# ScalarE side of the dense-gate stage: the block loop that evacuates and spills gates, and the semaphore target of the pieces split ahead

A Trainium2 kernel in raw Bass, reviewed for correctness before it was run.

## The reference

~~~python
import jax, jax.numpy as jnp
from jax import lax
import numpy as np
D_MODEL = 1024
BATCH = 1
SEQ = 512
DEPTH = 2
GRID_W = 64
N_FOURIER_GROUPS = 4
FOURIER_GROUP_DIM = 128
D_FOURIER = N_FOURIER_GROUPS * FOURIER_GROUP_DIM
N_Q_HEADS = 8
N_KV_HEADS = 2
HEAD_DIM = 64
D_ATTN = N_Q_HEADS * HEAD_DIM
D_KV = N_KV_HEADS * HEAD_DIM
ROPE_AXIS_DIM = HEAD_DIM // 2
ROPE_THETA = 10000.0
Q_BLOCK = 128
D_GATE = D_MODEL
SPLITS = [D_FOURIER,
          D_FOURIER + D_ATTN,
          D_FOURIER + D_ATTN + D_KV,
          D_FOURIER + D_ATTN + 2 * D_KV,
          D_FOURIER + D_ATTN + 2 * D_KV + D_GATE]
D_IN_PROJ = D_FOURIER + D_ATTN + 2 * D_KV + 2 * D_GATE
PEER_HEADS = 8
PEER_N_KEYS = 128
PEER_N_EXPERTS = PEER_N_KEYS * PEER_N_KEYS
PEER_TOPK = 16
PEER_QUERY_DIM = 256
PEER_HALF = PEER_QUERY_DIM // 2
PEER_TOKEN_BLOCK = 128
DEEPNORM_ALPHA = (2.0 * DEPTH) ** 0.25
DEEPNORM_BETA = (8.0 * DEPTH) ** -0.25
LN_EPS = 1e-5
RMS_EPS = 1e-6
kernel_name = "hybrid_fnet_gqa_peer_deepnorm_encoder"
def layer_norm(x, g, b):
    xf = x.astype(jnp.float32)
    mu = jnp.mean(xf, axis=-1, keepdims=True)
    xc = xf - mu
    var = jnp.mean(xc * xc, axis=-1, keepdims=True)
    return (xc * lax.rsqrt(var + LN_EPS) * g + b).astype(x.dtype)
def rms_norm(x, g):
    xf = x.astype(jnp.float32)
    ms = jnp.mean(xf * xf, axis=-1, keepdims=True)
    return (xf * lax.rsqrt(ms + RMS_EPS) * g).astype(x.dtype)
def axial_rope_tables(seq_len, dtype):
    rows = seq_len // GRID_W
    row_id = jnp.repeat(jnp.arange(rows, dtype=jnp.float32), GRID_W)
    col_id = jnp.tile(jnp.arange(GRID_W, dtype=jnp.float32), rows)
    inv_freq = 1.0 / (ROPE_THETA ** (jnp.arange(0, ROPE_AXIS_DIM, 2, dtype=jnp.float32) / ROPE_AXIS_DIM))
    ang_r = row_id[:, None] * inv_freq[None, :]
    ang_c = col_id[:, None] * inv_freq[None, :]
    ang = jnp.concatenate([ang_r, ang_r, ang_c, ang_c], axis=-1)
    return jnp.cos(ang).astype(dtype), jnp.sin(ang).astype(dtype)
def apply_axial_rope(x, cos, sin):
    xr = x.reshape(*x.shape[:-1], 2, 2, ROPE_AXIS_DIM // 2)
    rot = jnp.concatenate([-xr[..., 1:2, :], xr[..., 0:1, :]], axis=-2).reshape(x.shape)
    return x * cos[None, :, None, :] + rot * sin[None, :, None, :]
def fourier_mix(xf):
    b, s, _ = xf.shape
    xg = xf.reshape(b, s, N_FOURIER_GROUPS, FOURIER_GROUP_DIM).astype(jnp.float32)
    y = jnp.fft.fft2(xg, axes=(1, 3), norm="ortho").real
    return y.reshape(b, s, D_FOURIER).astype(xf.dtype)
def block_attention(q, k, v):
    b, s = q.shape[:2]
    nblk = s // Q_BLOCK
    grp = N_Q_HEADS // N_KV_HEADS
    qb = q.reshape(b, nblk, Q_BLOCK, N_KV_HEADS, grp, HEAD_DIM).transpose(1, 0, 3, 4, 2, 5)
    kt = k.transpose(0, 2, 1, 3)
    vt = v.transpose(0, 2, 1, 3)
    scale = HEAD_DIM ** -0.5
    def one_block(qblk):
        sc = jnp.einsum('bkgqd,bksd->bkgqs', qblk, kt).astype(jnp.float32) * scale
        p = jax.nn.softmax(sc, axis=-1)
        return jnp.einsum('bkgqs,bksd->bkgqd', p.astype(vt.dtype), vt)
    o = lax.map(one_block, qb)
    return o.transpose(1, 0, 4, 2, 3, 5).reshape(b, s, D_ATTN)
def peer_ffn(x, w_query, sub_keys, u_tab, v_tab):
    b, s, d = x.shape
    xt = x.reshape((b * s) // PEER_TOKEN_BLOCK, PEER_TOKEN_BLOCK, d)
    def one_block(xc):
        q = (xc @ w_query).reshape(-1, PEER_HEADS, 2, PEER_HALF)
        s1 = jnp.einsum('thd,hkd->thk', q[:, :, 0], sub_keys[:, 0]).astype(jnp.float32)
        s2 = jnp.einsum('thd,hkd->thk', q[:, :, 1], sub_keys[:, 1]).astype(jnp.float32)
        v1, i1 = lax.top_k(s1, PEER_TOPK)
        v2, i2 = lax.top_k(s2, PEER_TOPK)
        cand = (v1[..., :, None] + v2[..., None, :]).reshape(*v1.shape[:-1], PEER_TOPK * PEER_TOPK)
        cidx = (i1[..., :, None] * PEER_N_KEYS + i2[..., None, :]).reshape(*i1.shape[:-1], PEER_TOPK * PEER_TOPK)
        sv, pos = lax.top_k(cand, PEER_TOPK)
        eidx = jnp.take_along_axis(cidx, pos, axis=-1)
        gate = jax.nn.softmax(sv, axis=-1)
        u = u_tab[eidx]
        act = jax.nn.gelu(jnp.einsum('thkd,td->thk', u, xc), approximate=False)
        w = gate.astype(act.dtype) * act
        vv = v_tab[eidx]
        return jnp.einsum('thk,thkd->td', w, vv)
    return lax.map(one_block, xt).reshape(b, s, d)
def setup_inputs(seed: int = 0) -> dict:
    key = jax.random.key(seed)
    ks = jax.random.split(key, 20)
    nrm = jax.random.normal
    f32 = jnp.float32
    x = nrm(ks[0], (BATCH, SEQ, D_MODEL), f32)
    ln0_g = 1.0 + 0.02 * nrm(ks[1], (D_MODEL,), f32)
    ln0_b = 0.02 * nrm(ks[2], (D_MODEL,), f32)
    w_in = nrm(ks[3], (DEPTH, D_MODEL, D_IN_PROJ), f32) * D_MODEL ** -0.5
    b_gate = 0.01 * nrm(ks[4], (DEPTH, 2, D_MODEL), f32)
    q_norm_g = 1.0 + 0.02 * nrm(ks[5], (DEPTH, HEAD_DIM), f32)
    k_norm_g = 1.0 + 0.02 * nrm(ks[6], (DEPTH, HEAD_DIM), f32)
    w_branch_fourier = nrm(ks[7], (DEPTH, D_FOURIER, D_MODEL), f32) * D_FOURIER ** -0.5
    w_branch_attn = nrm(ks[8], (DEPTH, D_ATTN, D_MODEL), f32) * D_ATTN ** -0.5
    w_out = nrm(ks[9], (DEPTH, D_MODEL, D_MODEL), f32) * (DEEPNORM_BETA * D_MODEL ** -0.5)
    ln1_g = 1.0 + 0.02 * nrm(ks[10], (DEPTH, D_MODEL), f32)
    ln1_b = 0.02 * nrm(ks[11], (DEPTH, D_MODEL), f32)
    peer_w_query = nrm(ks[12], (DEPTH, D_MODEL, PEER_HEADS * PEER_QUERY_DIM), f32) * D_MODEL ** -0.5
    peer_sub_keys = nrm(ks[13], (DEPTH, PEER_HEADS, 2, PEER_N_KEYS, PEER_HALF), f32) * PEER_HALF ** -0.5
    peer_u = nrm(ks[14], (DEPTH, PEER_N_EXPERTS, D_MODEL), f32) * D_MODEL ** -0.5
    peer_v = nrm(ks[15], (DEPTH, PEER_N_EXPERTS, D_MODEL), f32) * (DEEPNORM_BETA * PEER_HEADS ** -0.5)
    ln2_g = 1.0 + 0.02 * nrm(ks[16], (DEPTH, D_MODEL), f32)
    ln2_b = 0.02 * nrm(ks[17], (DEPTH, D_MODEL), f32)
    return {"x": x, "ln0_g": ln0_g, "ln0_b": ln0_b, "w_in": w_in, "b_gate": b_gate,
            "q_norm_g": q_norm_g, "k_norm_g": k_norm_g,
            "w_branch_fourier": w_branch_fourier, "w_branch_attn": w_branch_attn,
            "w_out": w_out, "ln1_g": ln1_g, "ln1_b": ln1_b,
            "peer_w_query": peer_w_query, "peer_sub_keys": peer_sub_keys,
            "peer_u": peer_u, "peer_v": peer_v, "ln2_g": ln2_g, "ln2_b": ln2_b}
def reference(x, ln0_g, ln0_b, w_in, b_gate, q_norm_g, k_norm_g, w_branch_fourier,
              w_branch_attn, w_out, ln1_g, ln1_b, peer_w_query, peer_sub_keys,
              peer_u, peer_v, ln2_g, ln2_b):
    b, s, _ = x.shape
    x = layer_norm(x, ln0_g, ln0_b)
    cos, sin = axial_rope_tables(s, x.dtype)
    for l in range(DEPTH):
        h = x @ w_in[l]
        xf, q, k, v, g_f, g_a = jnp.split(h, SPLITS, axis=-1)
        y_f = fourier_mix(xf) @ w_branch_fourier[l]
        q = apply_axial_rope(rms_norm(q.reshape(b, s, N_Q_HEADS, HEAD_DIM), q_norm_g[l]), cos, sin)
        k = apply_axial_rope(rms_norm(k.reshape(b, s, N_KV_HEADS, HEAD_DIM), k_norm_g[l]), cos, sin)
        v = v.reshape(b, s, N_KV_HEADS, HEAD_DIM)
        y_a = block_attention(q, k, v) @ w_branch_attn[l]
        mixed = jax.nn.sigmoid(g_f + b_gate[l, 0]) * y_f + jax.nn.sigmoid(g_a + b_gate[l, 1]) * y_a
        x = layer_norm(DEEPNORM_ALPHA * x + mixed @ w_out[l], ln1_g[l], ln1_b[l])
        y_p = peer_ffn(x, peer_w_query[l], peer_sub_keys[l], peer_u[l], peer_v[l])
        x = layer_norm(DEEPNORM_ALPHA * x + y_p, ln2_g[l], ln2_b[l])
    return x
_drawn_inputs = setup_inputs
def setup_inputs(seed=0):
    import zlib
    import numpy as np
    out = dict(_drawn_inputs(seed))
    spreads = {}
    factors = {'b_gate': 8.0, 'q_norm_g': 8.0, 'k_norm_g': 8.0}
    for name, (base, spread) in spreads.items():
        noise = np.random.default_rng([zlib.crc32(name.encode()), seed]).standard_normal(out[name].shape)
        drawn = base * np.exp(spread * noise) if base else spread * noise
        out[name] = __import__('jax').numpy.asarray(drawn.astype(out[name].dtype))
    for name, factor in factors.items():
        out[name] = (out[name] * factor).astype(out[name].dtype)
    return out
~~~

## The kernel before

This version passed the check below.

Parts that the change does not touch are left out, as marked.

~~~python
from contextlib import ExitStack
import concourse.bass as bass
from concourse import mybir
F32 = mybir.dt.float32
F32R = mybir.dt.float32r
F16 = mybir.dt.float16
U32 = mybir.dt.uint32
ALU = mybir.AluOpType
ACT = mybir.ActivationFunctionType
AX_X = mybir.AxisListType.X
P = 128
S, D, DEPTH = 512, 1024, 2
TB, KD = S // P, D // P
GROUPS = 4
HEADS, KV_HEADS, HD = 8, 2, 64
PAIRS = HEADS // KV_HEADS
NORMED = HEADS + KV_HEADS
QKV = (HEADS + 2 * KV_HEADS) * HD
RH, KEYS, TOPK = 8, 128, 16
ALPHA = (2.0 * DEPTH) ** 0.25
LN_EPS, RMS_EPS = 1e-5, 1e-6
SCALE = float(HD) ** -0.5
LOWEST = -3.0e38
GATE_SCALE = 2.0 ** 15
PIECE = 2048
LANDINGS, SPLITS = 2, 2
CG = 4
HOTS = 4
NG = KEYS // CG
P_Q, P_XF, P_KV, P_DFT = 0, 2, 4, 5
P_GF, P_WF, P_GA, P_WA, P_OUT = 6, 10, 12, 16, 18
P_QUERY, P_TAB = 22, 30
NP = P_TAB + 4 * NG
EG = 16
E_BEFORE = 16
E_WITHIN = 2 * EG - E_BEFORE
KEYS_BESIDE = [0, 2]
E_EXP = 6
A_FIRST, A_PIECES = P_TAB + 4, E_BEFORE - 2 + E_WITHIN
assert A_FIRST % 2 == 0 and A_PIECES % 2 == 0
W_FIRST = 4
assert E_WITHIN == 2 * (S // 64)
BLOCK_ORDER = [(0, 0), (1, 0), (0, 1), (1, 1), (2, 0), (3, 0), (2, 1), (3, 1)]
P_VA = P_TAB + 2 * EG
P_UV = P_VA + 2 * (EG - 1)
V_LAST = NP - 2
assert P_UV + 4 * (NG - EG) == V_LAST and EG % 2 == 0 and NP % 2 == 0
SG = NG - EG - 1
S_UP = P_TAB + 2 * EG
S_FIRST = S_UP + 2
S_DOWN = S_FIRST + 2 * SG
S_LAST = S_DOWN + 2 * EG
NS = S_LAST + 2
assert SG % 2 == 1 and NS == NP - 2 * SG and A_FIRST + A_PIECES == S_FIRST
P1, P2, P3, P5, P4, P7, P6 = range(7)
SEVEN = [P1, P2, P3, P5, P4, P7, P6]
UNIT_SLOT = [2, 3, 0, 1, 0, 1, 2]
UNIT_BLOCK = [(0, 0), (1, 0), (1, 1), (0, 0), (1, 0), (0, 1), (1, 1)]
A11, A12, A22 = range(3)
S1, S2, S3, S4 = range(4)
UNIT_RAW = {P1: A11, P2: A12, P4: A22}
UNIT_SUM = {P3: S4, P5: S1, P7: S3, P6: S2}
HALF = S // 2
NCOS = HALF + 2
T_MID, T_SIN = 2 * NCOS, 3 * NCOS
C_IDENT, C_IOTA, C_DFT, C_COS, C_SIN = 0, 128, 256, 512, 768
N_CONST = 1024
# ... lines 68 to 84 left out
def build(nc, x, stream, keys, ln0, ln1, ln2, qk_gain, gate_bias, consts, out):
    ctx = ExitStack()
    with ctx:
        def sb(name, shape, dt=F32):
            return ctx.enter_context(nc.sbuf_tensor(name, shape, dt))
        def sem(name):
            return ctx.enter_context(nc.semaphore(name))
        def tally(name, pre, per):
            return Tally(sem(name), pre, per)
        X = sb("X", [P, TB, D])
# ... lines 95 to 99 left out
        C = sb("C", [P, N_CONST])
        LNP = sb("LNP", [P, 2, D])
        QKG = sb("QKG", [P, 2, HD])
        GB = sb("GB", [P, 2, KD])
# ... lines 104 to 148 left out
        PT = [overlay(f"PT{i}", kib, [P, TB, S]) for i, kib in enumerate((58, 66, 24))]
# ... lines 150 to 195 left out
        bank = [ctx.enter_context(nc.psum_tensor(f"bank{i}", [P, S], F32)) for i in range(8)]
        early_acts = nc.dram_tensor("early_acts", [EG * CG, P, S], F32, kind="Internal").ap()
        dense = nc.dram_tensor("dense_gates", [NG, P, S, CG], F32, kind="Internal").ap()
        landed = [sem(f"landed{i}") for i in range(LANDINGS)]
        high_part = tally("high_part", 0, 2 * (NS - A_PIECES - 2 * SG))
        high_within = tally("high_within", 0, 2 * A_PIECES)
        split = tally("split", 0, 2 * NS)
        used = tally("used", 0, NS)
        x_in = [sem(f"x_in{tb}") for tb in range(TB)]
        const_in = sem("const_in")
# ... lines 206 to 300 left out
        FILL = [("gf", m) for m in range(KD)] + [("wf", m) for m in range(KD)] + [("ga", m) for m in range(KD)]
        FILL_LEN = {"gf": KD, "wf": GROUPS, "ga": KD}
        FILL_DFT, FILL_Q, FILL_QK, FILL_FIRST, FILL_LAST, FILL_TURNED, FILL_VALUES = 10, 12, 4, 4, 4, 3, 4
        FILL_HALF = 4
        FILL_END = [sum(FILL_LEN[k] for k, _ in FILL[:i + 1]) for i in range(len(FILL))]
        beside = FILL_END[-1] - FILL_DFT - FILL_Q - FILL_QK - FILL_FIRST - FILL_LAST - FILL_TURNED - FILL_VALUES
        FILL_STEP = [FILL_FIRST] + [beside * (u + 1) // 30 - beside * u // 30 for u in range(30)] + [FILL_LAST]
        FILL_UNIT = [-2 if e <= FILL_DFT else -1 if e <= FILL_DFT + FILL_Q + FILL_QK else
                     min(sum(FILL_DFT + FILL_Q + FILL_QK + sum(FILL_STEP[:u + 1]) < e for u in range(32)), 31) for e in FILL_END]
        FILL_PER = {"gf": 2, "wf": 4, "ga": 2}
# ... lines 311 to 316 left out
        Y_UNITS = [0, 1, 2, 3]
# ... lines 318 to 341 left out
        TURN_LOW, TURN_HIGH = [0, 1, 2, 3], [4, 5, 6, 7]
        XF_BANK = [4, 5, 6, 7]
        CHAN_BANK = [6, 2, 3, 4, 5]
        COS_BANK, SIN_BANK = [7, 6, 2, 4], [0, 1, 3, 5]
        @block.sync
        def _(sp):
            flat = stream.rearrange("l n p w -> (l n) p w")
            for s in range(LANDINGS):
                for tb in (2 * s, 2 * s + 1):
                    sp.dma_start(X[:, tb, :], x[tb * P:(tb + 1) * P]).then_inc(x_in[tb], 16)
                if s == 0:
                    sp.dma_start(LNP[:], ln0.partition_broadcast(P)).then_inc(ln_in.sem, 16)
                sp.dma_start(landing[s][:], flat[s]).then_inc(landed[s], 16)
                if s == 0:
                    sp.dma_start(C[:], consts).then_inc(const_in, 16)
            def rounds(first, end, ahead):
                with sp.Fori(first, end) as r:
                    for s in range(LANDINGS):
                        sp.wait_ge(split.sem, r * (2 * LANDINGS) + 2 * (s - LANDINGS + 1 + ahead))
                        sp.dma_start(landing[s][:], flat[r * LANDINGS + s]).then_inc(landed[s], 16)
            def wide_rows(l, n):
                quarters = flat[l * NP + P_OUT + 2 * n:l * NP + P_OUT + 2 * n + 2]
                for s in range(LANDINGS):
                    sp.wait_ge(split.sem, split.at(l, 2 * (P_OUT + 2 * n + s - LANDINGS + 1)))
                    sp.dma_start(landing[s][:].rearrange("p (c w) -> p c w", c=2),
                                 quarters[:, :, s * PIECE // 2:(s + 1) * PIECE // 2].rearrange("c p w -> p c w")
                                 ).then_inc(landed[s], 16)
            def seven_pieces(l):
                def up_piece(k, s):
                    n = S_FIRST + 2 * k + s
                    sp.wait_ge(split.sem, split.at(l, 2 * (n - LANDINGS + 1)))
                    sp.dma_start(landing[s][:], flat[4 * k + (l * NP + P_UV + 4 + 2 * s)]).then_inc(landed[s], 16)
                def down_piece(k, s):
                    sp.dma_start(vraw[s][:].rearrange("p c w -> p (c w)"),
                                 flat[4 * k + (l * NP + P_UV + 5 + 2 * s)]).then_inc(v_landed[s].sem, 16)
                def plain_piece(n, s, piece):
                    sp.wait_ge(split.sem, split.at(l, 2 * (n + s - LANDINGS + 1)))
                    sp.dma_start(landing[s][:], flat[l * NP + piece]).then_inc(landed[s], 16)
                for s in range(2):
                    plain_piece(S_UP, s, P_UV + 2 * s)
# ... lines 382 to 399 left out
            for l in range(DEPTH):
                fewer = l * (NS - NP)
                rounds(begin, (l * NP + P_OUT) // LANDINGS, fewer)
                for n in range(2):
# ... lines 404 to 413 left out
        def _(pool):
# ... lines 415 to 421 left out
            def split_round(l, r, skipped, halves=in_two, sevens=None):
                for s in range(LANDINGS):
                    pool.wait_ge(landed[s], l * (8 * NS) + (r * 16 + 16))
                    pool.wait_ge(used.sem, used.at(l, r * LANDINGS + (s - SPLITS + 1)))
                    pool.sem_inc(went_on, 1)
# ... lines 427 to 433 left out
            def first_round():
                for s in range(LANDINGS):
                    pool.wait_ge(landed[s], 16)
                    pool.sem_inc(went_on, 1)
                    for h in range(2):
# ... lines 439 to 479 left out
            def pieces_of(l):
# ... lines 481 to 490 left out
                split_round(l, S_DOWN // LANDINGS, A_PIECES + 2 * SG, in_two,
                            [[7 * SG - 7 + (P4 + 1), 7 * SG - 7 + (P7 + 1)], [7 * SG, 7 * SG]])
                with pool.Fori(S_DOWN // LANDINGS + 1, NS // LANDINGS) as r:
                    split_round(l, r, A_PIECES + 2 * SG)
            first_round()
# ... lines 496 to 500 left out
        def _(act):
# ... lines 502 to 512 left out
            with act.Fori(0, DEPTH) as l:
# ... lines 514 to 523 left out
                    act.wait_ge(used.sem, used.at(l, P_XF + c // 2 + 1))
                    nc.scalar.copy(xfT[:, c, :], bank[XF_BANK[c]][:]).then_inc(xf_copied.sem, 1)
                for h in range(2):
                    act.wait_ge(used.sem, used.at(l, P_KV + 1))
                    nc.scalar.copy(qkv[:, 2 * h:2 * h + 2, S:QKV],
                                   bank[h][:].rearrange("p (t c) -> p t c", t=2)).then_inc(kv_copied.sem, 1)
                act.wait_ge(chan_done.sem, chan_done.at(l, 1))
                nc.scalar.copy(mid_h[0:1].rearrange("p g c -> p (g c)"), bank[CHAN_BANK[0]][0:1, :]
                               ).then_inc(chan_high.sem, 1)
                for g in range(GROUPS):
                    act.wait_ge(chan_done.sem, chan_done.at(l, g + 2))
                    nc.scalar.copy(Zh[:, g, :, :].rearrange("p a c -> p (a c)"), bank[CHAN_BANK[g + 1]][:]
                                   ).then_inc(chan_high.sem, 1)
                for g in range(GROUPS):
                    if g == GROUPS // 2:
                        act.wait_ge(q_roped.sem, q_roped.at(l, 1))
                        for h in range(2):
                            nc.scalar.copy(q_split[:, 2 * h:2 * h + 2, :, 0, :],
                                           qkv[:, 2 * h:2 * h + 2, 0:S].rearrange("p t (h d) -> p t h d", d=HD)
                                           ).then_inc(q_high.sem, 1)
                    act.wait_ge(*y_ready(l, g))
                    nc.scalar.copy(sines[:, g, :], bank[SIN_BANK[g]][:, 0:HALF]).then_inc(sines_copied.sem, 1)
                def fill_gates(u):
                    for i, (kind, m) in enumerate(FILL):
                        if FILL_UNIT[i] != u or kind == "wf":
                            continue
                        act.wait_ge(*filled(l, i))
                        dst, w, done = (Gf, 0, gatef) if kind == "gf" else (Ga, 1, gatea)
                        nc.scalar.activation(dst[:, m, :], bank[6 + i % 2][:], ACT.Sigmoid,
                                             bias=GB[:, w, m:m + 1]).then_inc(done.sem, 1)
                def stack_copy(i):
                    act.wait_ge(qk_turned.sem, qk_turned.at(l, i + 1))
                    dst = stacked(i)
                    nc.scalar.copy(dst, bank[i % 6][0:dst.shape[0], :]).then_inc(qk_copied.sem, 1)
                act.wait_ge(par_in.sem, par_in.at(l, 32))
                act.wait_ge(y_summed.sem, y_summed.at(l, GROUPS))
                fill_gates(-2)
                for i in range(HEADS):
                    if i == HEADS // 2:
                        root(root_in.at(l, 2), slice(TB * HEADS, TB * NORMED))
                    stack_copy(i)
                act.wait_ge(k_roped.sem, k_roped.at(l, 1))
                nc.scalar.copy(k_split[:, :, :, 1, :],
                               qkv[:, :, HEADS * HD:NORMED * HD].rearrange("p t (g d) -> p t g d", d=HD)
                               ).then_inc(k_high.sem, 1)
                for i in range(HEADS, HEADS + 4):
                    stack_copy(i)
                def p_copy(u):
                    n, tb = u // TB, u % TB
                    act.wait_ge(p_turned.sem, p_turned.at(l, u + 1))
                    if n == 2:
                        act.wait_ge(y_low.sem, y_low.at(l, GROUPS))
                    if n >= 3:
                        act.wait_ge(pv_done.sem, pv_done.at(l, (n - 3) // 2 + 1))
                    nc.scalar.copy(PT[n % 3][:, :, tb * P:(tb + 1) * P],
                                   bank[2 + u % 2][:].rearrange("p (s t) -> p s t", s=TB)).then_inc(p_copied.sem, 1)
                def o_copy(j):
                    act.wait_ge(pv_done.sem, pv_done.at(l, j + 1))
                    nc.scalar.copy(oTh[:, j, :], bank[4 + j % 2][:]).then_inc(o_high.sem, 1)
                fill_gates(-1)
                for u in range(32):
                    act.wait_ge(max_ready.sem, max_ready.at(l, u + 1))
                    if u >= 2:
                        act.wait_ge(p_turned.sem, p_turned.at(l, u - 1))
                    nc.scalar.activation(prob[:, u % 2, :], bank[u % 2][:], ACT.Exp, bias=att[:, 1, u:u + 1],
                                         scale=SCALE, accum_out=att[:, 2, u:u + 1]).then_inc(exped.sem, 1)
                    if u >= 1:
                        fill_gates(u - 1)
                        p_copy(u - 1)
                    if u in Y_UNITS:
                        g = Y_UNITS.index(u)
                        act.wait_ge(y_summed.sem, y_summed.at(l, g + 1))
                        nc.scalar.copy(yTh[:, g, :], yf[:, g, :]).then_inc(y_high.sem, 1)
                    if u % (2 * TB) == 2 and u > 2 * TB:
                        o_copy(u // (2 * TB) - 1)
                p_copy(31)
                o_copy(PAIRS - 1)
                fill_gates(31)
                for m in range(KD):
                    act.wait_ge(mixed.sem, mixed.at(l, m + 1))
                    nc.scalar.copy(XTh[:, m, :], bank[m % 4][:]).then_inc(mixed_high.sem, 1)
                act.dma_start(keyT[:], keys[l]).then_inc(key_in.sem, 16)
                root(root_in.at(l, 3), slice(0, 2))
                xt_parts([0, 1], [4, 5, 6, 7], lambda n: xt_bank.at(l, TB + n), by_half)
                root(root_in.at(l, 4), slice(2, 4))
                xt_parts([2, 3], [4, 5, 6, 7], lambda n: xt_bank.at(l, 2 * TB + n), by_half)
                act.wait_ge(x_normed.sem, x_normed.at(l, TB))
                act.dma_start(LNP[:], ln2[l].partition_broadcast(P)).then_inc(ln_in.sem, 16)
                def ks_copy(h):
                    act.wait_ge(key_scored.sem, key_scored.at(l, h + 1))
                    if h >= 2:
                        act.wait_ge(head_cut.sem, head_cut.at(l, h - 1))
                    for f in range(2):
                        ins = nc.scalar.copy(ks[:, h % 2, f, :, :].rearrange("p t k -> p (t k)"),
                                             bank[4 + 2 * (h % 2) + f][:])
                    ins.then_inc(ks_copied.sem, 1)
                for h in range(RH):
                    act.wait_ge(used.sem, used.at(l, P_QUERY + h + 1))
                    if h >= 2:
                        act.wait_ge(key_scored.sem, key_scored.at(l, h - 1))
                    for f in range(2):
                        ins = nc.scalar.copy(qrT[:, h % 2, f, :], bank[2 * (h % 2) + f][:])
                    ins.then_inc(qr_copied.sem, 1)
                    if h >= 1:
                        ks_copy(h - 1)
                def early_gelu(n, ready, reuse):
                    slot = reuse[1]
                    act.wait_ge(*ready)
                    if reuse[0] is not None:
                        act.wait_ge(early_saved[slot].sem, reuse[0])
                    nc.scalar.activation(early[:, slot, :], bank[slot][:], ACT.Gelu).then_inc(early_out.sem, 1)
                    act.wait_ge(early_out.sem, early_out.at(l, n + 1))
                    act.dma_start(early_acts[n], early[:, slot, :]).then_inc(early_saved[slot].sem, 16)
                def high_ahead(b, n):
                    s = n % SPLITS
                    act.wait_ge(landed[s], l * (8 * NS) + (b * 16 + ((P_TAB + n) // 2 * 16 + 16)))
                    act.wait_ge(used.sem, used.at(l, 2 * b + (P_TAB + n - SPLITS + 1)))
                    for h in range(2):
                        w = slice(h * PIECE // 2, (h + 1) * PIECE // 2)
                        nc.scalar.copy(part_h[s][:, w], landing[s][:, w]).then_inc(high_within.sem, 1)
                def early_piece(i, base, first, chunks=range(2)):
                    for c in chunks:
                        slot = (2 * i + c) % 4
                        n = 2 * base + (2 * i + c)
                        ready = ((early_first.sem, early_first.at(l, base + (i + 1))) if c == 0
                                 else (used.sem, used.at(l, base + (P_TAB + i + 1))))
                        left = None if first and 2 * i + c < 4 else early_saved[slot].at(
                            l, 8 * base + 16 * ((2 * i + c) // 4))
                        early_gelu(n, ready, (left, slot))
                for i in range(E_BEFORE - 1):
                    if i == E_EXP:
                        act.wait_ge(sv_shifted.sem, sv_shifted.at(l, 1))
                        nc.scalar.activation(route[:, :, 2, :], sv[:].rearrange("p t h k -> p t (h k)"),
                                             ACT.Exp).then_inc(sv_exped.sem, 1)
                    early_piece(i, 0, True)
                    if i >= A_FIRST - P_TAB - 2:
                        high_ahead(0, i + 2)
                    if i == 1:
                        ks_copy(RH - 1)
                for tb in range(TB):
                    act.wait_ge(route_turned.sem, route_turned.at(l, tb + 1))
                    ts = slice(tb * P, (tb + 1) * P)
                    nc.scalar.copy(routeT[:, :, ts], bank[4 + tb][:, 0:3 * P].rearrange("p (a t) -> p a t", a=3)
                                   ).then_inc(route_copied.sem, 1)
                    nc.scalar.copy(idx16[:, :, ts], bank[4 + tb][:, 0:2 * P].rearrange("p (a t) -> p a t", a=2))
                    nc.scalar.activation(wth[:, ts], bank[4 + tb][:, 2 * P:3 * P], ACT.Copy,
                                         scale=GATE_SCALE).then_inc(w_split.sem, 1)
                early_piece(E_BEFORE - 1, 0, True)
                high_ahead(0, E_BEFORE + 1)
                def gate_block(b, first):
                    for k in range(2):
                        if not first:
                            act.wait_ge(spilled[k].sem, spilled[k].at(l, 16 * b))
                        for q in range(8):
                            act.wait_ge(gated.sem, gated.at(l, 16 * b + (8 * k + q + 1)))
                            dst = spill[:, k, :, 4 * q:4 * q + 4, :].rearrange("p g t j -> p t g j")
                            nc.scalar.activation(dst, bank[4 + q % 4][:].rearrange("p (t g j) -> p t g j", t=4, j=CG),
                                                 ACT.Copy, scale=1.0 / GATE_SCALE).then_inc(gate_copied.sem, 1)
                            if q % 4 == 3:
                                early_half(b, 2 * k + q // 4)
                            if q == 7:
                                high_ahead(b, E_BEFORE + 2 + k)
                        act.wait_ge(gate_copied.sem, gate_copied.at(l, 16 * b + 8 * (k + 1)))
                        dd = dense.rearrange("g p (b t) j -> b p g (t j)", t=32)
                        act.dma_start(dd[2 * b + k], spill[:, k, :, :, :].rearrange("p g t j -> p g (t j)")
                                      ).then_inc(spilled[k].sem, 16)
                def early_half(b, c):
                    slot = (2 * E_BEFORE + c) % 4
                    piece = E_BEFORE + c // 2
                    ready = ((early_first.sem, early_first.at(l, 2 * b + (piece + 1))) if c % 2 == 0
                             else (used.sem, used.at(l, 2 * b + (P_TAB + piece + 1))))
                    left = early_saved[slot].at(l, 16 * b + 16 * ((2 * E_BEFORE + c) // 4))
                    early_gelu(4 * b + (2 * E_BEFORE + c), ready, (left, slot))
                gate_block(0, True)
                with act.Fori(1, S // 64) as b:
                    gate_block(b, False)
                for k in range(2):
                    act.wait_ge(spilled[k].sem, spilled[k].at(l, 16 * (S // 64)))
                act.dma_start(gate[0][:], dense[EG]).then_inc(gate_in[0].sem, 16)
                for slot in range(4):
                    act.wait_ge(early_saved[slot].sem, early_saved[slot].at(l, 16 * EG))
                for tb in range(TB):
                    ins = nc.scalar.activation(X[:, tb, :], X[:, tb, :], ACT.Copy, scale=ALPHA)
                ins.then_inc(scaled.sem, 1)
                def fetch(g, par, acts_too):
                    act.dma_start(gate[par][:], dense[g]).then_inc(gate_in[par].sem, 16)
                    if acts_too:
                        act.dma_start(acts_in[par][:], early_acts[bass.ds(g * CG, CG)].rearrange("c p t -> p c t")
                                      ).then_inc(acts_back[par].sem, 16)
                def down_highs(q, par, tile_free, next_group):
                    act.wait_ge(*tile_free)
                    for c in range(CG):
                        act.wait_ge(w_full.sem, w_full.at(l, CG * q + (CG * (NG - EG) + c + 1)))
                        nc.scalar.copy(Wh[par][:, c, :], bank[c][:]).then_inc(w_high.sem, 1)
                    if next_group is not None:
                        fetch(next_group, par, True)
                def activate(a, c, piece_done):
                    if c % 2 == 0:
                        act.wait_ge(u_first.sem, u_first.at(l, 2 * a + (c // 2 + 1)))
                    else:
                        act.wait_ge(used.sem, used.at(l, piece_done))
                    nc.scalar.activation(bank[c][:], bank[c][:], ACT.Gelu).then_inc(act_out.sem, 1)
                def raw_highs(a, par, p):
                    act.wait_ge(s_added.sem, s_added.at(l, 6 * a + (3 * p + 3)))
                    nc.scalar.copy(raw_h[par][:, A11, p, :], bank[2 * p][:, 0:HALF]).then_inc(s_high.sem, 1)
                    nc.scalar.copy(raw_h[par][:, A12:A22 + 1, p, :], halves_of(bank[2 * p + 1][:])).then_inc(s_high.sem, 1)
                def sum_highs(par, p):
                    nc.scalar.copy(sum_h[par][:, :, p, :], sum_of[par][:, :, p, :]).then_inc(s_high.sem, 1)
                def end_highs(half):
                    for c in (2 * half, 2 * half + 1):
                        act.wait_ge(w_full.sem, w_full.at(l, CG * SG + c + 1))
                        nc.scalar.copy(end_h[:, c, :], bank[c][:]).then_inc(w_high.sem, 1)
                def up_high(k, s, h, ready):
                    act.wait_ge(landed[s], l * (8 * NS) + (16 * k + (8 * S_FIRST + 16)))
                    act.wait_ge(*ready)
                    w = slice(h * PIECE // 2, (h + 1) * PIECE // 2)
                    nc.scalar.copy(part_h[s][:, w], landing[s][:, w]).then_inc(u_high.sem, 1)
                def down_high(i):
                    nc.scalar.copy(unit(part_h, i), block_of(*UNIT_BLOCK[i])).then_inc(v_high.sem, 1)
                def seven_group(k, par, last):
                    def multiplied(n):
                        return seven_done.sem, seven_done.at(l, 7 * k + n)
                    def added(n):
                        return t_added.sem, t_added.at(l, 4 * k + n)
                    next_par, ups = 1 - par, 2 * k + S_FIRST
                    act.wait_ge(*multiplied(0))
                    act.wait_ge(used.sem, used.at(l, ups))
                    act.wait_ge(v_landed[0].sem, v_landed[0].at(l, 16 * k + 16))
                    down_high(P1)
                    down_high(P2)
                    activate(k + 1, 0, None)
                    act.wait_ge(v_landed[1].sem, v_landed[1].at(l, 16 * k + 16))
                    down_high(P3)
                    activate(k + 1, 1, ups + 1)
                    act.wait_ge(*added(1))
                    down_high(P5)
                    if last:
                        end_highs(0)
                    up_high(k, 1, 0, multiplied(P1 + 1))
                    if not last:
                        raw_highs(k + 1, next_par, 0)
                        sum_highs(next_par, 0)
                    up_high(k, 1, 1, multiplied(P2 + 1))
                    act.wait_ge(*multiplied(P3 + 1))
                    act.wait_ge(*added(4))
                    down_high(P4)
                    act.wait_ge(*multiplied(P5 + 1))
                    act.wait_ge(*added(2))
                    down_high(P7)
                    activate(k + 1, 2, None)
                    act.wait_ge(*added(3))
                    down_high(P6)
                    activate(k + 1, 3, ups + 2)
                    if last:
                        end_highs(1)
                    else:
                        up_high(k + 1, 0, 0, multiplied(P4 + 1))
                        raw_highs(k + 1, next_par, 1)
                        sum_highs(next_par, 1)
                    if last:
                        fetch(EG - 1, 0, True)
                    else:
                        fetch(k + (EG + 2), 0, False)
                    if not last:
                        up_high(k + 1, 0, 1, multiplied(P7 + 1))
                for p in range(2):
                    activate(0, 2 * p, None)
                    activate(0, 2 * p + 1, S_UP + p + 1)
                    if p == 0:
                        for h in range(2):
                            up_high(0, 0, h, (used.sem, used.at(l, S_UP + 1)))
                    raw_highs(0, 0, p)
                    sum_highs(0, p)
                fetch(EG + 1, 0, False)
                with act.Fori(0, SG // 2) as m:
                    for par in range(2):
                        seven_group(2 * m + par, par, False)
                seven_group(SG - 1, 0, True)
                act.wait_ge(seven_done.sem, seven_done.at(l, 7 * SG))
                fetch(0, 1, True)
                down_highs(0, 0, (v_low.sem, v_low.at(l, 7 * SG)), 1)
                down_highs(1, 1, (used.sem, used.at(l, S_DOWN + 2)), 2)
                with act.Fori(1, EG // 2 - 1) as m:
                    for par in range(2):
                        down_highs(2 * m + par, par, (used.sem, used.at(l, 4 * m + (S_DOWN + 2 * par))), 2 * m + (par + 1))
                for par in range(2):
                    down_highs(EG - 2 + par, par, (used.sem, used.at(l, S_DOWN + 2 * (EG - 2 + par))), None)
                root(root_in.at(l, 5), slice(0, 2))
                with act.If_lt(act.to_reg(l), DEPTH - 1):
# ... lines 813 to 815 left out
        def _(dve):
# ... lines 817 to 860 left out
            with dve.Fori(0, DEPTH) as l:
# ... lines 862 to 1109 left out
                dve.sem_inc(went_on, 1)
                hot_rows(0, True)
                with dve.Fori(1, S // 64) as b:
                    hot_rows(b, False)
# ... lines 1114 to 1188 left out
                INTO = {P1: acc[0], P5: acc[1], P7: acc[2], P6: acc[3]}
                INTO_X = {P2: (0, 0), P3: (0, 1), P4: (1, 0)}
# ... lines 1191 to 1266 left out
                with dve.Fori(0, SG // 2) as m:
                    for par in range(2):
                        seven_group(2 * m + par, par, False)
                seven_group(SG - 1, 0, True)
                dve_group(0, 0, (v_low.sem, v_low.at(l, 7 * SG)))
                gather_seven()
# ... lines 1273 to 1278 left out
                for pair in range(2):
                    for tb in (2 * pair, 2 * pair + 1):
                        dve.wait_ge(*rows_ready(l, 1, tb, NS))
                        for h in range(2):
                            xs = X[:, tb, h * S:(h + 1) * S]
# ... lines 1284 to 1293 left out
        def _(pe):
# ... lines 1295 to 1312 left out
            with pe.Fori(0, DEPTH) as l:
# ... lines 1314 to 1352 left out
                for g in range(GROUPS):
                    ins = nc.tensor.matmul(bank[CHAN_BANK[0]][0:1, g * P:(g + 1) * P], xfT[:, g, HALF:HALF + 1],
                                           dft[:, 0:P], start=True, stop=True)
                ins.then_inc(chan_done.sem, 1)
                pe.wait_ge(q_copied.sem, q_copied.at(l, TB))
                pe.wait_ge(folded.sem, folded.at(l, 1))
                for g in range(GROUPS):
                    for a in range(4):
                        ins = nc.tensor.matmul(bank[CHAN_BANK[g + 1]][:, a * P:(a + 1) * P],
                                               even_odd[:, g, a // 2, (a % 2) * P:(a % 2 + 1) * P],
                                               dft[:, (a // 2) * P:(a // 2 + 1) * P], start=True, stop=True)
                    ins.then_inc(chan_done.sem, 1)
                pe.wait_ge(kv_copied.sem, kv_copied.at(l, 2))
                ph, pl = piece(P_DFT, P_DFT % 2, 1)
                for g in range(GROUPS):
# ... lines 1368 to 1372 left out
                    w = slice(T_MID, T_MID + NCOS)
                    product(yc, mid_h[0:1, g, :], mid_l[0:1, g, :], ph[0:1, w], pl[0:1, w], False, True)
                    for a in range(2):
                        w = slice(T_SIN + a * HALF, T_SIN + (a + 1) * HALF)
                        ins = product(ys, Zh[:, g, 2 + a, :], Zl[:, g, 2 + a, :], ph[:, w], pl[:, w], a == 0, a == 1)
                    ins.then_inc(y_done.sem if g < GROUPS - 1 else used.sem, 1)
                def scores(u):
                    h, tb = u // TB % KV_HEADS * PAIRS + u // TB // KV_HEADS, u % TB
                    q, g = stacked(h)[:, tb * P:(tb + 1) * P], h // PAIRS
                    if u >= 2:
                        pe.wait_ge(exped.sem, exped.at(l, u - 1))
                    nc.tensor.matmul(bank[u % 2][:], q, k_stack[g][:], start=True, stop=False)
                    nc.tensor.matmul(bank[u % 2][:], q, k_low[g][:], start=False,
                                     stop=True).then_inc(scored.sem, 1)
                def turn_probs(u):
                    pe.wait_ge(prob_ready.sem, prob_ready.at(l, u + 1))
# ... lines 1389 to 1528 left out
                def early_product(i, base, j, first):
                    c, k = divmod(j, KD)
                    slot = (2 * i + c) % 4
                    if k == 0:
                        piece(base + (P_TAB + i), i % 2, c)
                    if k == 0 and not (first and 2 * i + c < 4):
                        pe.wait_ge(early_out.sem, early_out.at(l, 2 * base + (2 * i + c - 3)))
# ... lines 1536 to 1540 left out
                def key_scores(h):
# ... lines 1542 to 1546 left out
                    for f in range(2):
                        for tb in range(TB):
                            ins = nc.tensor.matmul(bank[4 + 2 * (h % 2) + f][:, tb * P:(tb + 1) * P],
                                                   qrT[:, h % 2, f, tb * P:(tb + 1) * P], keyT[:, 2 * h + f, :],
                                                   start=True, stop=True)
                    ins.then_inc(key_scored.sem, 1)
                key_scores(0)
# ... lines 1554 to 1559 left out
                for i in range(E_BEFORE - 1):
                    for j in range(2 * KD):
                        if i == 0 and j == KD:
                            pe.wait_ge(qr_copied.sem, qr_copied.at(l, RH))
                        early_product(i, 0, j, True)
                    if i in KEYS_BESIDE:
                        key_scores(RH - 2 + KEYS_BESIDE.index(i))
# ... lines 1567 to 1572 left out
                for j in range(2 * KD):
                    early_product(E_BEFORE - 1, 0, j, True)
                def dense_gates(b, first):
                    for q in range(16):
# ... lines 1577 to 1580 left out
                        for t in range(4):
                            dst = bank[4 + q % 4][:, t * P:(t + 1) * P]
                            at = (slice(None), q // 2 % HOTS, 2 * (q % 2) + t // 2, slice(None), t % 2)
                            nc.tensor.matmul(dst, hot1[at], hot2h[at], start=True, stop=False)
                            ins = nc.tensor.matmul(dst, hot1[at], hot2l[at], start=False, stop=True)
                        ins.then_inc(gated.sem, 1)
                        if q % 2 == 1:
# ... lines 1588 to 1590 left out
                pe.wait_ge(w_split.sem, w_split.at(l, TB))
                dense_gates(0, True)
                with pe.Fori(1, S // 64) as b:
                    dense_gates(b, False)
# ... lines 1595 to 1677 left out
def shape_tables():
# ... lines 1679 to 1690 left out
    sign = np.tile(np.repeat([-1.0, 1.0], HD // 4), 2)
# ... lines 1692 to 1705 left out
def kernel(x, ln0_g, ln0_b, w_in, b_gate, q_norm_g, k_norm_g, w_branch_fourier, w_branch_attn, w_out,
# ... lines 1707 to 1712 left out
    DF = GROUPS * P
    stream = np.zeros((DEPTH, NP, P, PIECE), np.float32)
    for l in range(DEPTH):
# ... lines 1716 to 1732 left out
        v = np.asarray(peer_v[l]).reshape(KEYS, NG, CG, 2, S).transpose(1, 3, 0, 2, 4).reshape(2 * NG, P, PIECE)
        st[P_TAB:P_VA] = u[0:2 * EG]
        st[P_VA:P_UV] = v[0:2 * (EG - 1)]
        st[P_UV:V_LAST:2] = u[2 * EG:]
# ... lines 1737 to 1751 left out
    args = [nc.dram_tensor(n, a.shape, F32, kind="ExternalInput").ap() for n, a in arrays.items()]
    out = nc.dram_tensor("out", (S, D), F32, kind="ExternalOutput").ap()
# ... lines 1754 to 1759 left out
~~~

## The change

The ScalarE program evacuates the dense gates from PSUM, spills them to DRAM by 64-token blocks, and finishes the early expert activations beside them. The change emits the block body only inside the `act.Fori(1, S // 64)` loop, which saves the instructions of a separately unrolled copy. It also writes the `landed` target in `high_ahead` as one flat sum of a layer term, a block term and a constant.

~~~diff
--- before.py
+++ after.py
@@ -635,9 +635,9 @@
                     act.wait_ge(early_out.sem, early_out.at(l, n + 1))
                     act.dma_start(early_acts[n], early[:, slot, :]).then_inc(early_saved[slot].sem, 16)
                 def high_ahead(b, n):
                     s = n % SPLITS
-                    act.wait_ge(landed[s], l * (8 * NS) + (b * 16 + ((P_TAB + n) // 2 * 16 + 16)))
+                    act.wait_ge(landed[s], l * (8 * NS) + b * 16 + ((P_TAB + n) // 2 * 16 + 16))
                     act.wait_ge(used.sem, used.at(l, 2 * b + (P_TAB + n - SPLITS + 1)))
                     for h in range(2):
                         w = slice(h * PIECE // 2, (h + 1) * PIECE // 2)
                         nc.scalar.copy(part_h[s][:, w], landing[s][:, w]).then_inc(high_within.sem, 1)
@@ -693,9 +693,8 @@
                     ready = ((early_first.sem, early_first.at(l, 2 * b + (piece + 1))) if c % 2 == 0
                              else (used.sem, used.at(l, 2 * b + (P_TAB + piece + 1))))
                     left = early_saved[slot].at(l, 16 * b + 16 * ((2 * E_BEFORE + c) // 4))
                     early_gelu(4 * b + (2 * E_BEFORE + c), ready, (left, slot))
-                gate_block(0, True)
                 with act.Fori(1, S // 64) as b:
                     gate_block(b, False)
                 for k in range(2):
                     act.wait_ge(spilled[k].sem, spilled[k].at(l, 16 * (S // 64)))
~~~

## The check

The check is the build for the chip, then a run in the instruction-level simulator with its race detector on. The run must end, and the outputs must be finite and agree with the reference within bounds. The ways it can end:

A. it passes
B. a data race: two accesses to the same memory (SBUF, PSUM or DRAM) that nothing orders, a PSUM bank conflict among them
C. a semaphore race: a wait that different increments can meet, or an increment or clear that is not ordered with a wait and can change what the wait sees
D. deadlock or hang: instructions wait on each other for ever, whether the build finds the cycle, the simulator stops, or the run times out
E. NaN or inf turns up in an output or on the way
F. wrong values: finite, but they differ from the reference by more than the check allows
G. a read of memory that was never written or still holds another tile's data, or an access out of bounds
H. the build refuses the kernel: no space, an operand or instruction that the hardware rules do not allow, or a check of the builder such as low-precision accumulation
I. the chip stops the program with an error

## The review, before the run

**The `landed` target in `high_ahead`.** The old and new expressions are the same sum with different brackets. For l=0, b=0, n=4 both give (34 // 2) * 16 + 16 = 288. With `b` a Python 0 the middle term vanishes, and with `b` a loop value it is an affine sum of two loop values, as in `used.at(l, 2 * b + ...)`. The value is unchanged. The only remaining risk is the builder's handling of the expression, which looks small.

**Trip count of the gate blocks.** S // 64 is 8. PE still runs `dense_gates(0, True)` and then `pe.Fori(1, S // 64)`, which is eight blocks. DVE still runs `hot_rows(0, True)` and then seven trips. ScalarE now runs only b = 1..7. Every count that block 0 supplied on ScalarE must therefore be checked.

**`spilled[k]`.** The visible increments are the two spill DMAs at the end of each k in `gate_block`, 16 each. The first instruction of the loop's first trip is `act.wait_ge(spilled[k].sem, spilled[k].at(l, 16 * b))`. With l=0, b=1, k=0 the target is 16 above the base. Before the change, block 0's DMA supplied those 16. Now no spill has been issued, so the semaphore stands at its base. The DMA that would raise it comes later on ScalarE itself, behind this wait. ScalarE cannot pass. The closing wait of `16 * (S // 64)` = 128 likewise needs eight spills per half, while seven trips give 112.

**`gate_copied`.** Even without the first wait, block 1 waits for `gate_copied.at(l, 16 * b + 8 * (k + 1))`, which is 24 at k=0. Only 8 copies would have been made.

**`early_out`.** Pieces 0..15 give 32 activations, n = 0..31. Block 0 held n = 32..35. Block 1's `early_half` starts at n = 4 + 32 = 36, raises the count to 33, then waits for `early_out.at(l, n + 1)` = 37. This is a third wait that ScalarE can never satisfy on its own.

**`high_within`.** The calls before the blocks cover n = 4..16 and then 17, which is 14 pieces. Eight blocks of two make 30 = `A_PIECES`. Dropping block 0 leaves 28 pieces, 56 increments against the declared 60. n = 18 and 19 never get a high part.

**Other engines.** PE can fill `bank[4 + q % 4]` for q = 0..3. Its fifth quarter reuses bank 4, which needs a gate copy from ScalarE that never comes; the wait is in omitted lines, but the previous version passed with that reuse ordered. DVE's hot rows have `HOTS` = 4 buffers and wait on PE in turn. The stream splitter and the SP loads stop when pieces are no longer consumed. No other visible increment feeds `spilled[0]`.

**Races before the stall.** ScalarE's work up to this point is unchanged: `route_copied`, `w_split`, `early_piece(E_BEFORE - 1, 0, True)` and `high_ahead(0, E_BEFORE + 1)`. PE still waits for `w_split` before it overwrites banks 4..7. The other engines' waits are untouched, so they stop rather than run over live data. No new unordered access is visible.

**Uninitialised or wrong data.** Rows of `dense` for tokens 0..63 would never be written, and neither would `early_acts` entries 32..35. Their reads lie after the waits that block, so neither a NaN nor a wrong value is reached.

**Build rules.** No shape, dtype, operand or allocation changes. The `first` argument is still supplied as `False`, and the removed copy only reduces the instruction count.

The place that deserves the least trust is the entry to `with act.Fori(1, S // 64) as b`, whose first wait assumes a block 0 that ScalarE no longer runs.

Chances: A 1%, B 1%, C 1%, D 94%, E 0%, F 1%, G 1%, H 1%, I 0%.

Forecast: D

## The result

The version deadlocked.

~~~text
DeadlockException: Deadlock detected!
simulate(): machine quiescent with 24 timeline(s) still parked — deadlock:
  core 0 I-12153: parked on SemWait { wait: SyncWait { sync_type: semaphore, id: 104, ant_name: Some("split"), wait_mode: sem_ge_reg, wait_value: None, wait_reg: Some("SP_tmp_182") }, receive_overhead_ns: 0 }
  core 0 I-12223: parked on SemWait { wait: SyncWait { sync_type: semaphore, id: 173, ant_name: Some("spilled0"), wait_mode: sem_ge_reg, wait_value: None, wait_reg: Some("Activation_tmp_2168") }, receive_overhead_ns: 4 }
  core 0 I-4976: parked on SemWait { wait: SyncWait { sync_type: semaphore, id: 171, ant_name: Some("gated"), wait_mode: sem_ge_reg, wait_value: None, wait_reg: Some("DVE_tmp_3219") }, receive_overhead_ns: 7 }
  core 0 I-4977: parked on DeviceAcquire { device: Engine { engine: DVE, component: WAIT_STAGE }, role: OTHER, parts: DeviceParts { mask: 65535, mode: 0 } }
  core 0 I-4979: parked on DeviceAcquire { device: Engine { engine: DVE, component: WAIT_STAGE }, role: OTHER, parts: DeviceParts { mask: 65535, mode: 0 } }
  core 0 I-648: parked on SemWait { wait: SyncWait { sync_type: semaphore, id: 103, ant_name: Some("high_within"), wait_mode: sem_ge_reg, wait_value: None, wait_reg: Some("Pool_tmp_645") }, receive_overhead_ns: 35 }
  core 0 I-650: parked on DeviceAcquire { device: Engine { engine: Pool, component: WAIT_STAGE }, role: OTHER, parts: DeviceParts { mask: 65535, mode: 0 } }
  core 0 I-9803: parked on DeviceAcquire { device: Engine { engine: PE, component: WAIT_STAGE }, role: OTHER, parts: DeviceParts { mask: 65535, mode: 0 } }
  core 0 I-9803: parked on SemWait { wait: SyncWait { sync_type: semaphore, id: 172, ant_name: Some("gate_copied"), wait_mode: sem_ge_reg, wait_value: None, wait_reg: Some("PE_tmp_9800") }, receive_overhead_ns: 29 }
  core 0 I-9804: parked on DeviceAcquire { device: Engine { engine: PE, component: WAIT_STAGE }, role: OTHER, parts: DeviceParts { mask: 65535, mode: 0 } }
  core 0 I-9805: parked on DeviceAcquire { device: Engine { engine: PE, component: WAIT_STAGE }, role: OTHER, parts: DeviceParts { mask: 65535, mode: 0 } }
  core 0 I-9806: parked on DeviceAcquire { device: Engine { engine: PE, component: WAIT_STAGE }, role: OTHER, parts: DeviceParts { mask: 65535, mode: 0 } }
  core 0 I-9807: parked on DeviceAcquire { device: Engine { engine: PE, component: WAIT_STAGE }, role: OTHER, parts: DeviceParts { mask: 65535, mode: 0 } }
  core 0 I-9808: parked on DeviceAcquire { device: Engine { engine: PE, component: WAIT_STAGE }, role: OTHER, parts: DeviceParts { mask: 65535, mode: 0 } }
[cut]
~~~

## The repair

A later version passed the same check. Against the failing version:

~~~diff
--- before.py
+++ after.py
@@ -688,25 +688,24 @@
                         act.dma_start(dd[2 * b + k], spill[:, k, :, :, :].rearrange("p g t j -> p g (t j)")
                                       ).then_inc(spilled[k].sem, 16)
                 def early_half(b, c):
                     slot = (2 * E_BEFORE + c) % 4
                     piece = E_BEFORE + c // 2
                     ready = ((early_first.sem, early_first.at(l, 2 * b + (piece + 1))) if c % 2 == 0
                              else (used.sem, used.at(l, 2 * b + (P_TAB + piece + 1))))
                     left = early_saved[slot].at(l, 16 * b + 16 * ((2 * E_BEFORE + c) // 4))
                     early_gelu(4 * b + (2 * E_BEFORE + c), ready, (left, slot))
+                gate_block(0, True)
                 with act.Fori(1, S // 64) as b:
                     gate_block(b, False)
                 for k in range(2):
                     act.wait_ge(spilled[k].sem, spilled[k].at(l, 16 * (S // 64)))
                 act.dma_start(gate[0][:], dense[EG]).then_inc(gate_in[0].sem, 16)
-                for slot in range(4):
-                    act.wait_ge(early_saved[slot].sem, early_saved[slot].at(l, 16 * EG))
                 for tb in range(TB):
                     ins = nc.scalar.activation(X[:, tb, :], X[:, tb, :], ACT.Copy, scale=ALPHA)
                 ins.then_inc(scaled.sem, 1)
                 def fetch(g, par, acts_too):
                     act.dma_start(gate[par][:], dense[g]).then_inc(gate_in[par].sem, 16)
                     if acts_too:
                         act.dma_start(acts_in[par][:], early_acts[bass.ds(g * CG, CG)].rearrange("c p t -> p c t")
                                       ).then_inc(acts_back[par].sem, 16)
                 def down_highs(q, par, tile_free, next_group):
~~~

## Which parts matter

Each of these was run through the same check:

- only the part of the repair at lines 697 to 697 (from `with act.Fori(1, S // 64) as b:`) of the failing version: passed the check
- only the part of the repair at lines 702 to 703 (from `for slot in range(4):`) of the failing version: deadlocked, as before

## Why

**The fault.** The change deletes `gate_block(0, True)` from the ScalarE program and leaves `with act.Fori(1, S // 64) as b:` as it was. `S // 64` is 8, so ScalarE runs blocks 1 to 7. PE still runs `dense_gates(0, True)` and DVE still runs `hot_rows(0, True)`, each followed by seven more blocks.

**Where ScalarE stops.** The first instruction of the loop, at l=0, b=1, k=0, is `act.wait_ge(spilled[k].sem, spilled[k].at(l, 16 * b))`. It asks for 16 above the layer's base. The only visible increment of `spilled[0]` is the spill DMA at the end of the k=0 half of the same `gate_block`, so it comes after this wait in ScalarE's own program. Block 0, entered with `first` true, used to skip the wait and issue that DMA. Waiter and holder are now the same engine, waiter first, and the semaphore stays at its base. The message shows this as `spilled0` with an `Activation_tmp` register. It must be the b=1 wait, because ScalarE cannot reach any later wait on `spilled[0]` without passing it.

**The other engines are parked behind ScalarE.**
- PE waits for `gate_copied` inside its dense-gate work. ScalarE's gate copies all stand after ScalarE's parked wait.
- DVE waits for `gated`. PE's further `gated` increments come after PE's parked wait.
- Pool waits for `high_within`. Before the blocks, ScalarE calls `high_ahead` for n = 4..17, which is 14 pieces and 28 increments. The next, n = 18, was in block 0, and the calls that remain are behind the parked wait.
- SP waits for `split`, which the piece-splitting work raises as it advances. The exact lines are not printed.

**The repair.** Inserting `gate_block(0, True)` before the loop is the cure; that part alone passed the check. Block 0 needs no earlier spill. It supplies the 16 that b=1 waits for on each `spilled[k]`. It also brings the closing count to 8 × 16 = 128, the `high_within` total to 60 = 2 * `A_PIECES`, and the activations n = 32..35 back into the stream.

This restores work and does not merely quiet the checker. Without block 0, the `dense` rows of tokens 0..63 and `early_acts` entries 32..35 would never be written. Lowering the wait targets instead would leave those bytes unwritten (not run).

**Lines that have nothing to do with it.** The removal of the `for slot in range(4):` loop with its `early_saved` waits, run alone, deadlocked as before. Those waits stand after the point where ScalarE stops. The rewritten `landed` sum in `high_ahead` has the same value as before and is kept in the version that passes.

**What is not settled.** The removed `early_saved` waits were a visible order between the last stores into `early_acts` and the later `fetch(..., True)` reads. The full repair passed without them; what else orders the two is not worked out here. The body of `Tally` and PE's `gate_copied` wait are not printed, so PE's exact quarter is not counted here.

## On a chip

It would hang on the chip as well, because ScalarE waits for a count that, in the printed code, only a later DMA in its own program raises. This rests on the code, and on the Trainium skill's "Debugging Trainium Hangs", which names an unsatisfiable set of semaphore waits as a cause of kernel hangs.

## The review in hindsight

The forecast was right. The deciding step was to set the first wait of the loop's first trip, 16 above the base at b=1, against its only visible increment: "The DMA that would raise it comes later on ScalarE itself, behind this wait." The tool names that semaphore for ScalarE.

The fallback waits were ordered less carefully. The review says "Even without the first wait, block 1 waits for `gate_copied.at(l, 16 * b + 8 * (k + 1))`" and that "Only 8 copies would have been made." Before any copy stands `act.wait_ge(gated.sem, gated.at(l, 16 * b + (8 * k + q + 1)))`, which asks for 17 at b=1. PE's block 0 gives at most 16 and itself needs gate copies to go on, so no copy would be made.

The `early_out` paragraph likewise passes over the earlier wait on `early_saved[slot]`. At b=1, c=0 that wait asks for 16 + 128 = 144, while slot 0 has had 8 saves, which is 128.

The review explained the splitter's stop by pieces no longer consumed. The message shows Pool waiting for `high_within`, the high parts that ScalarE makes. None of this changes the answer.

## What to carry to other kernels

When a peeled first trip is removed from before a loop, look at the loop's first wait with the first index put in, and find which instruction raised that count. If the only one left comes later in the same engine's program, the engine stops there, and engines that need its later work park behind it. Also compare the trip counts of every engine that shares the stage; here PE and DVE kept eight blocks while ScalarE had seven.
